# A change to a kernel

A Trainium2 kernel in raw Bass. Each change is traced through the code before it is run; then its result is given, and at the end why.

## The inputs

From the reference program:

~~~python
D_MODEL = 1024
BATCH = 1
SEQ = 128
DEPTH = 1
DEC_BATCH = 1
DEC_SEQ = 1024
PAST_LEN = 256
GRID_W = 64
D_MIX = D_MODEL
POOL_W = D_MIX // 2
POOL_WINDOWS = (2, 4, 8, 16)
N_POOL_GROUPS = 4
POOL_GROUP_DIM = POOL_W // N_POOL_GROUPS
MLSTM_W = D_MIX - POOL_W
MLSTM_HEADS = 4
MLSTM_HEAD_DIM = MLSTM_W // MLSTM_HEADS
QK_CONV_W = 3
CHUNK = 64
D_FF = 2816
N_GATE_COLS = 4 * MLSTM_HEADS
IN_COLS = POOL_W + 4 * MLSTM_W + N_GATE_COLS
ALPHA = (2.0 * DEPTH) ** 0.25
BETA = (8.0 * DEPTH) ** -0.25
LN_EPS = 1e-5
kernel_name = 'hybrid_pool_mlstm_diffusion_step'
_drawn_inputs = setup_inputs
def setup_inputs(seed: int = 0) -> dict:
    key = jax.random.key(seed)
    ks = jax.random.split(key, 26)
    f32 = jnp.float32
    def nrm(k, shape, s):
        return jax.random.normal(k, shape, f32) * s
    H, DH = MLSTM_HEADS, MLSTM_HEAD_DIM
    gate_base = jnp.array([0.0, 3.0, 0.0, 3.0], f32)[None, :, None]
    return {
        'x_prompt': nrm(ks[0], (BATCH, SEQ, D_MODEL), 1.0),
        'x_sample': nrm(ks[1], (DEC_BATCH, DEC_SEQ, D_MODEL), 1.0),
        'c': nrm(ks[2], (DEC_BATCH, D_MODEL), 1.0),
        'state_C': nrm(ks[3], (DEC_BATCH, DEPTH, 2, H, DH, DH), DH ** -0.5),
        'state_n': nrm(ks[4], (DEC_BATCH, DEPTH, 2, H, DH), 0.5),
        'state_m': nrm(ks[5], (DEC_BATCH, DEPTH, 2, H), 1.0),
        'c_ctx': nrm(ks[6], (D_MODEL,), 1.0),
        'w_ada': nrm(ks[7], (DEPTH, D_MODEL, 6 * D_MODEL), D_MODEL ** -0.5),
        'b_ada': nrm(ks[8], (DEPTH, 6 * D_MODEL), 0.02),
        'w_in': nrm(ks[9], (DEPTH, D_MODEL, IN_COLS), D_MODEL ** -0.5),
        'b_gates': (gate_base + nrm(ks[10], (DEPTH, 4, H), 0.5)).reshape(DEPTH, N_GATE_COLS),
        'w_qk_conv': nrm(ks[11], (DEPTH, QK_CONV_W, 2 * MLSTM_W), QK_CONV_W ** -0.5),
        'hn_g': 1.0 + nrm(ks[12], (DEPTH, MLSTM_W), 0.05),
        'w_pool': nrm(ks[13], (DEPTH, N_POOL_GROUPS, POOL_GROUP_DIM, POOL_GROUP_DIM), POOL_GROUP_DIM ** -0.5),
        'pool_scale': 1.0 + nrm(ks[14], (DEPTH, POOL_W), 0.05),
        'w_out': nrm(ks[15], (DEPTH, D_MIX, D_MODEL), BETA * D_MIX ** -0.5),
        'ln1_g': 1.0 + nrm(ks[16], (DEPTH, D_MODEL), 0.05),
        'ln1_b': nrm(ks[17], (DEPTH, D_MODEL), 0.02),
        'w_up': nrm(ks[18], (DEPTH, D_MODEL, 2 * D_FF), D_MODEL ** -0.5),
        'w_dw': nrm(ks[19], (DEPTH, 3, 3, D_FF), 1.0 / 3.0),
        'b_dw': nrm(ks[20], (DEPTH, D_FF), 0.02),
        'w_down': nrm(ks[21], (DEPTH, D_FF, D_MODEL), BETA * D_FF ** -0.5),
        'ln2_g': 1.0 + nrm(ks[22], (DEPTH, D_MODEL), 0.05),
        'ln2_b': nrm(ks[23], (DEPTH, D_MODEL), 0.02),
    }
def setup_inputs(seed=0):
    import zlib
    import numpy as np
    out = dict(_drawn_inputs(seed))
    spreads = {}
    factors = {'state_C': 8.0,
     'state_n': 8.0,
     'state_m': 8.0,
     'hn_g': 8.0,
     'pool_scale': 4.685,
     'ln1_b': 2.748,
     'b_dw': 8.0,
     'ln2_b': 2.913}
    for name, (base, spread) in spreads.items():
        noise = np.random.default_rng([zlib.crc32(name.encode()), seed]).standard_normal(out[name].shape)
        drawn = base * np.exp(spread * noise) if base else spread * noise
        out[name] = __import__('jax').numpy.asarray(drawn.astype(out[name].dtype))
    for name, factor in factors.items():
        out[name] = (out[name] * factor).astype(out[name].dtype)
    return out
~~~

## The kernel

This version passes the check below. Parts that the changes do not touch are left out, as marked.

~~~python
import concourse.bass as bass
from concourse import mybir
import numpy as np
from contextlib import ExitStack
F32 = mybir.dt.float32
F32R = mybir.dt.float32r
ALU = mybir.AluOpType
ACT = mybir.ActivationFunctionType
P = 128
DM = 1024
KT = DM // P
LAT, CTX = 1024, 128
T = LAT + CTX
NT = T // P
LT = NT - 1
# ... lines 16 to 21 left out
FF = 2816
FT = FF // P
# ... lines 24 to 27 left out
UC = 512
RAWN = 4
# ... lines 30 to 34 left out
U_UP = U_OUT + KT * 2
N_PLAIN = 2
U_S = U_UP + 4 * N_PLAIN
N_PROD = 7
N_BODY = 4
U_DOWN = U_S + N_PROD * (FT - N_PLAIN)
BODIES = (FT - N_PLAIN) // N_BODY
assert BODIES * N_BODY == FT - N_PLAIN and U_UP % 4 == 0 and U_DOWN % 4 == 0
TH = T // 2
TC = TH // 2
KF = FT // 2
KD = KF * 7
# ... lines 47 to 52 stand in the diff
AC = 512
AB = AC // P
KH = KT // 2
ADA1_BLOCKS = (2, 0, 3, 1)
# ... lines 57 to 60 left out
N_ADA2 = 3 * DM // AC
N_ADA3 = DM // AC
# ... lines 63 to 92 left out
def layer(nc, x_prompt, x_sample, c, state_C, state_n, state_m, c_ctx, w_ada, b_ada, w_in, b_gates,
          w_qk_conv, hn_g, w_pool, pool_scale, w_out, ln1_g, ln1_b, w_up, w_dw, b_dw, w_down,
          ln2_g, ln2_b, inv_count, y_prompt, y_sample, new_C, new_n, new_m, scan_rows, gate_rows, pool_out, x1_rows, u_rows, t_rows):
    with ExitStack() as stack, nc.allow_non_contiguous_dma(reason="normaliser column of the state, stabiliser rows"):
        def sem(name):
            return stack.enter_context(nc.semaphore(name))
        top = [(nc.sbuf_base + 63) // 64 * 64]
        def place(name, shape, at=None, dt=F32):
            size = 4 * int(np.prod(shape[1:]))
            if at is None:
                at = top[0]
                top[0] = (at + size + 31) // 32 * 32
            return nc.alloc_sbuf_tensor_at(name, shape, dt, offset=(at + 31) // 32 * 32)
# ... lines 106 to 158 left out
        top[0] = work_at + 16 * T
# ... lines 160 to 179 left out
        top[0] = tmp_at
        arow = place("arow", [2, 2, AC], tmp_at + 4 * 4 * AC + 8 * AC)
        aacc = place("aacc", [P, 2, AC], tmp_at)
        top[0] = tmp_at + 4 * 2 * AC
# ... lines 184 to 200 left out
        yt_last = place("yt_last", [P, DM], u_at)
        yt = place("yt", [P, 3, DM], u_at + big // 2)
        grows = place("grows", [P, 2, DM], u_at + big // 2 + 12 * DM)
        wo_v = place("wo_v", [P, 8, UC], u_at + big // 2 + 20 * DM, F32R)
        assert u_at + big // 2 + 20 * DM + 32 * UC <= hacc_at
        wo_h = place("wo_h", [P, NT, UC], hacc_at, F32R)
        tb = place("tb", [P, 2, DM], work_at)
        wo_w = place("wo_w", [P, 4, UC], work_at + 8 * DM, F32R)
        lnrows = place("lnrows", [P, 2, DM], cs_at + 16 * UC)
        wo_s = place("wo_s", [P, 12, UC], cs_at, F32R)
        assert cs_at + 48 * UC <= nc.sbuf_usable_end
        tf = place("tf", [P, 4, KH, TH], u_at)
        tlo = place("tlo", [P, 4, KH, TH], u_at, F32R)
# ... lines 214 to 220 stand in the diff
        xhi = place("xhi", [P, 2, UC], dt=F32R)
        xlo = place("xlo", [P, 2, UC], dt=F32R)
        assert top[0] <= nc.sbuf_usable_end, (top[0], nc.sbuf_usable_end)
# ... lines 224 to 232 left out
        u_raw = place("u_raw", [P, ARING, UX], M0 + row)
        w_raw = place("w_raw", [P, ARING, UC], M0 + big)
        v_raw = place("v_raw", [P, RAWN, UC], raw_at + 16 * UC)
        top[0] = u_at
        uhi = place("uhi", [P, ARING, UX], dt=F32R)
        dwhi = place("dwhi", [P, ARING, UC], dt=F32R)
        assert top[0] <= u_at + big // 2
        top[0] = u_at + big
# ... lines 241 to 278 left out
        first, second = slice(0, TH), slice(TH, T)
# ... lines 280 to 297 left out
        raw_in = [sem(f"raw_in{b}") for b in range(RAWN)]
        whi_ready, wlo_dve, wlo_pool, pe_unit = sem("whi_ready"), sem("wlo_dve"), sem("wlo_pool"), sem("pe_unit")
# ... lines 300 to 337 left out
        y_out = [sem(f"y_out{b}") for b in range(4)]
# ... lines 339 to 353 left out
        st_in, st_out, SI_0 = x_in[1], x_in[2], 16 * (NT // 3)
        st_step, SS_0 = tb_ready, NT
# ... lines 356 to 359 left out
        (xwhi_ready, xwlo_ready), XW_0 = (hn_ready, hrstd_ready), NT
        (t_formed, s_formed), F_0 = (hvar_ready, h_shifted), NT
# ... lines 362 to 364 left out
        def chain(engine, semaphore):
            count = [0]
            def link(ins):
                count[0] += 1
                ins.then_inc(semaphore, 1)
                engine.wait_ge(semaphore, count[0])
# ... lines 371 to 377 left out
        def times(b):
            return len(range(b, NT, 4))
# ... lines 380 to 405 left out
        D_U1, D_U2, D_S2, D_S1, D_S4, D_S3, D_U4 = range(7)
        SET = (0, 1, 0, 1, 1, 0, 0)
        TILE_OF = (LT, 4, 5, 6, 7, 0, 1, 2, 3)
# ... lines 409 to 414 stand in the diff
            return ((wlo_pool, U_OUT + 1 - U_LO + U_DOWN - U_UP + m + 1) if m < N_POOL_LO else
                    (wlo_dve, U_LO + 2 * KT - 1 + m - N_POOL_LO + 1))
        def u_index(p, j):
            return KF * {D_U1: 0, D_U2: 1, D_U4: 2}[p] + j
# ... lines 419 to 424 left out
        def u_landed(p, j):
            n = u_index(p, j)
            return u_in[n % ARING], UI_0[n % ARING] + 16 * (n // ARING + 1)
        def w_landed(m):
            return w_in_[m % ARING], WI_0[m % ARING] + 16 * (m // ARING + 1)
        def x_landed(p, j):
            n = x_index(p, j)
            return raw_in[n % RAWN], raw_done(n)
        def v_landed(p, j):
            n = v_index(p, j)
            return v_in[n % RAWN], VI_0[n % RAWN] + 16 * (n // RAWN + 1)
        def d_landed(n):
            return d_in[n % 4], DI_0[n % 4] + 16 * (n // 4 + 1)
        def u_source(p, j):
            if p in (D_U1, D_U2):
                return u_raw[:, u_index(p, j) % ARING, :]
            if p == D_U4:
# ... lines 442 to 448 stand in the diff
            return v_raw[:, v_index(p, j) % RAWN, :]
        def place_of(p, j):
            m = KF * p + j
            if p < D_S3:
                return m % ARING
            n = (m - KF * D_S3) % (2 * ARING)
            return (KF * D_S3 + n) % ARING if n < ARING else n
        def place_free(p, j):
            m = KF * p + j
            if p < D_S3 or m < KF * D_S3 + ARING:
                return U_DOWN + m - ARING + 1
            return U_DOWN + (KF * D_U2 + KF if m < KF * D_S3 + 2 * ARING else m - 2 * ARING + 1)
        def u_split(p, j):
            n = place_of(p, j)
            if n >= ARING:
                return xuhi[n - ARING][:, :], xulo[n - ARING][:, :]
            wide = UX if p in (D_U1, D_U2) else UC
            return uhi[:, n, 0:wide], ulo[:, n, 0:wide]
        def w_split(p, j):
            n = place_of(p, j)
            return (xdhi[n - ARING][:, :], xdlo[n - ARING][:, :]) if n >= ARING else (dwhi[:, n, :], dwlo[:, n, :])
# ... lines 470 to 475 left out
        def wait_raw_free(eng, n):
            if n >= RAWN:
                wait_lo(eng, n - RAWN)
# ... lines 479 to 482 left out
        def raw_done(r):
            return 16 * (U_S // RAWN + FT - N_PLAIN + r // RAWN + 1)
        def h_bank(ck):
            return 5 if ck < LT else 7
        def raw_wait(eng, n):
            eng.wait_ge(raw_in[n % RAWN], 16 * (n // RAWN + 1))
# ... lines 489 to 491 left out
        def _(sp):
# ... lines 493 to 504 left out
            def load_proj(n):
# ... lines 506 to 508 left out
                sp.dma_start(raw[:, n % RAWN, :].rearrange("p (k n) -> p k n", k=KH),
                             proj_v[:, half * KH:(half + 1) * KH, col:col + P]
                             ).then_inc(raw_in[n % RAWN], 16)
# ... lines 512 to 522 left out
            for j in range(2):
                sp.dma_start(rowsd[0:NTAP * FT // 2, j, :],
                             taps_v[j * NTAP * FT // 2:(j + 1) * NTAP * FT // 2, :]).then_inc(rowsd_in, 16)
# ... lines 526 to 583 left out
            def load_out(n):
# ... lines 585 to 587 left out
                sp.dma_start(raw[:, n % RAWN, :], w_out[0, k * P:(k + 1) * P, half * UC:(half + 1) * UC]
                             ).then_inc(raw_in[n % RAWN], 16)
# ... lines 590 to 597 left out
            def load_x(i):
                if i >= 4:
                    sp.wait_ge(y_out[i % 4], 16 * (i // 4))
                    sp.wait_ge(tb_ready, i - 3)
                sp.dma_start(yrow(i), x_rows(x_sample, x_prompt, TOK_ORDER[i])).then_inc(y_in[i % 4], 16)
            def store_x1(i):
                sp.wait_ge(x1_ready, i + 1)
                sp.dma_start(x1_rows[TOK_ORDER[i]], yrow(i)).then_inc(y_out[i % 4], 16)
# ... lines 606 to 630 left out
            def load_up(i, col):
                for q in range(4):
                    if i is None:
                        wait_raw_free(sp, U_UP + q)
                    else:
                        free, count = lo_ready(U_UP + q)
                        sp.wait_ge(free, 4 * i + (count - RAWN))
                    unit = up_v[:, (q % 2) * KT // 2:(q % 2 + 1) * KT // 2, bass.ds(col + (FF if q < 2 else 0), P)]
                    sp.dma_start(raw[:, q, :].rearrange("p (k n) -> p k n", k=KT // 2), unit).then_inc(raw_in[q], 16)
            def load_block(q, col, dst):
                unit = up_v[:, (q % 2) * KT // 2:(q % 2 + 1) * KT // 2, bass.ds(col + (FF if q < 2 else 0), P)]
                sp.dma_start(dst.rearrange("p (k n) -> p k n", k=KT // 2), unit).then_inc(raw_in[q], 16)
# ... lines 643 to 652 left out
            def store_u(i, par, count):
                sp.wait_ge(u_ready, count)
                sp.dma_start(u_rows[bass.ds(P * i, P), :], val[:, par, :]).then_inc(u_out[par], 16)
            def load_st(n):
                for half in range(2):
                    sp.dma_start(st[:, 2 * half:2 * half + 2, :].rearrange("p a n -> p (a n)"),
# ... lines 659 to 665 stand in the diff
                if jj == 0 and blk == 0:
                    sp.wait_ge(pe_unit, U_S)
                for q in (2, 0):
                    load_block(q, col, raw[:, q, :])
# ... lines 670 to 672 left out
                if blk is not None:
                    m = N_BODY * b + jj
                    sp.wait_ge(ada3_used, N_BODY * b + (jj + 1))
                    sp.dma_start(adaw2[:, :], w_ada[0, bass.ds(P * m - blk * DM, P), 5 * DM + blk * AC:5 * DM + (blk + 1) * AC]
# ... lines 677 to 690 stand in the diff
            for blk in range(N_ADA3):
                with sp.Fori(2 * blk, 2 * blk + 2) as b:
                    for jj in range(N_BODY):
                        up_loads(b, jj, blk)
            for jj in range(N_BODY - 1):
                up_loads(BODIES - 1, jj)
            def at(ready):
                sp.wait_ge(*ready)
# ... lines 699 to 702 left out
            def load_u(p, j):
                n = u_index(p, j)
                dst, done = u_raw[:, n % ARING, :], u_in[n % ARING]
                if p == D_U1 and j < ARING:
                    sp.wait_ge(pe_unit, U_DOWN - N_PROD + 1)
                    sp.wait_ge(pe_ada, N_ADA1 + N_ADA2 + 1)
                elif p == D_U1:
                    if j < ARING + N_POOL_LO:
                        at(ulo_count(j - ARING))
                    sp.wait_ge(s_formed, s_count("S3 ahead", j - ARING))
                elif p == D_U2:
                    at((s_formed, s_count("S3 ahead", j + KF - ARING)) if j < ARING else ulo_count(KF * D_U2 + j - ARING))
                else:
                    at(ulo_count(KF * D_U2 + j + KF - ARING if j < ARING else KF * D_U4 + j - ARING))
                if p == D_U4:
# ... lines 718 to 725 stand in the diff
                if p in (D_U1, D_U2, D_S4):
                    load_cols(dst, j + (0 if p == D_U1 else KF), int(p == D_S4), done)
                else:
                    sp.dma_start(dst, t_rows[T_ROW[p], P * j:P * (j + 1), :]).then_inc(done, 16)
            def load_x(p, j):
                n = x_index(p, j)
                if n >= RAWN:
                    sp.wait_ge(xwlo_ready, XW_0 + n - RAWN + 1)
                else:
                    at(lo_ready(U_DOWN - N_PROD + 3) if j == 1 else (wsum_ready, V_0 + 4 * (FT - N_PLAIN)))
                load_cols(raw[:, n % RAWN, :], j + (KF if p == D_U2 else 0), 1, raw_in[n % RAWN])
            def load_v(p, j):
                n = v_index(p, j)
                if n < RAWN:
                    sp.wait_ge(pe_unit, U_DOWN)
                elif p == D_U2:
                    sp.wait_ge(s_formed, s_count("S2", j - RAWN))
                elif p == D_S2:
                    sp.wait_ge(s_formed, s_count("S2", j + KF - RAWN) if j < RAWN else s_count("S4", j - RAWN))
                else:
                    sp.wait_ge(s_formed, s_count("S4", j + KF - RAWN) if j < RAWN else s_count("S3", j - RAWN))
                load_rows(v_raw[:, n % RAWN, :], j + (0 if p == D_S4 else KF), slice(UC, LAT) if p == D_S2 else slice(0, UC),
                          v_in[n % RAWN])
            def load_d(p, j):
                n = d_index(p, j)
                if p == D_U1:
                    sp.wait_ge(pe_unit, U_DOWN - 2 if j < 4 else U_DOWN)
# ... lines 753 to 760 left out
            def store_y(i):
                t = TILE_OF[i]
                sp.wait_ge(z_ready, i + 1)
                sp.dma_start(x_rows(y_sample, y_prompt, t), z[t][:, :]).then_inc(y_out[i % 4], 16)
            sp.wait_ge(growT_ready, 3)
            sp.dma_start(gate_rows, growT2[:, :]).then_inc(gate_out, 16)
            for par in both:
                sp.wait_ge(u_out[par], UO_0 + 16 * (FT // 2 - 2))
# ... lines 769 to 774 left out
            store_u(FT - 2, FT % 2, FT - 1)
            for j in range(4, KF):
# ... lines 777 to 780 left out
                if j == 7:
                    store_u(FT - 1, (FT - 1) % 2, FT)
            for par in both:
                sp.wait_ge(u_out[par], UO_0 + 16 * (FT // 2))
            for b in range(4):
                sp.wait_ge(y_out[b], 16 * times(b))
            for j in range(KF):
                load_u(D_U2, j)
# ... lines 789 to 795 stand in the diff
                sp.dma_start(lnrows2[:, row_, :], vector[0].partition_broadcast(P)).then_inc(ln_in, 16)
            for j in range(KF):
                load_w(D_S2, j)
# ... lines 799 to 809 left out
            for j in range(KF):
                load_w(D_S3, j)
            for j in range(KF):
                load_w(D_U4, j)
                load_u(D_U4, j)
# ... lines 815 to 820 left out
            for half in range(2):
                cols = slice(half * DM // 2, (half + 1) * DM // 2)
                sp.wait_ge(zl_ready, ZL_0 + half + 1)
                sp.dma_start(x_rows(y_sample, y_prompt, TILE_OF[NT - 1])[:, cols], z[TILE_OF[NT - 1]][:, cols]
                             ).then_inc(y_out[(NT - 1) % 4], 16)
            for b in range(4):
                sp.wait_ge(y_out[b], 16 * (2 * times(b) + (b == (NT - 1) % 4)))
            sp.wait_ge(state_out, 80)
        @block.tensor
        def _(pe):
# ... lines 831 to 885 left out
            def first_tiles(half, k):
                kk = half * KH + k
                pe.wait_ge(h1lo_ready, kk + 1)
                for tile in range(2):
# ... lines 890 to 898 left out
                    if k == KH - 1:
                        last.then_inc(pe_unit, 1)
# ... lines 901 to 959 left out
            def misc_job(job):
                _, h, part = job
# ... lines 962 to 969 left out
            def pool_job(j):
                g, part = divmod(j, 3)
# ... lines 972 to 976 left out
                mm(ps[:, 7, 0:GN], wpl[:, g, :], qk[:, H + g, grp(part)], start=True, stop=True).then_inc(pe_pool, 1)
            gate_transposes()
            for n in range(4, 2 * NPROJ):
# ... lines 980 to 983 left out
                for g in range(NG):
                    last = proj_group(n, bank + g, g)
                    if g == NG - 1:
                        last.then_inc(pe_unit, 1)
# ... lines 988 to 997 left out
            def o_unit(n, g):
# ... lines 999 to 1003 left out
                if g == NG - 1:
                    last.then_inc(pe_unit, 1)
# ... lines 1006 to 1158 left out
            for i in range(2, NT):
# ... lines 1160 to 1163 left out
                for j in range(2 * KT):
# ... lines 1165 to 1167 left out
                    if i == NT - 1:
                        last.then_inc(pe_unit, 1)
# ... lines 1170 to 1181 left out
            def first_group(part, n):
                g = GRP_ORDER[n]
                pe.wait_ge(h2lo_ready, GT * (n + 1))
                pe.wait_ge(out_used, (((7, 7, 8), (8, 9, 9))[part])[g])
                for q in (2 * part, 2 * part + 1):
                    wait_lo(pe, U_UP + q)
                    last = first_up(q, g)
                    if n == NG - 1:
                        last.then_inc(pe_unit, 1)
# ... lines 1191 to 1198 left out
            def plain_tile():
                for q in range(4):
# ... lines 1201 to 1211 left out
                    last.then_inc(pe_unit, 1)
            def seven(b, jj, aux=None):
                j, done = N_BODY * b, jj + 1
                for n, (bank, (b_hi, b_lo), _) in enumerate(PRODUCTS):
                    pe.wait_ge(wlo_pool, s_lo(b, jj, n))
                    if n == 0:
                        pe.wait_ge(g_out, j + (N_PLAIN + jj))
                    elif n == 1:
                        pe.wait_ge(val_copied, V_0 + N_PLAIN)
                        pe.wait_ge(c12_added, j + (A_0 + jj))
                    elif n == 2:
                        pe.wait_ge(x1_copied, j + (X_0 + done))
                    elif n == 4:
                        pe.wait_ge(x2_copied, j + (X_0 + done))
                    elif n == 5:
                        pe.wait_ge(x5_copied, j + (C_0 + done))
                    elif n == 6:
                        pe.wait_ge(c22_added, j + (C_0 + done))
                    if n in (1, 2):
                        pe.wait_ge(tlo_pool, L_0 + n)
                    elif n in (4, 6):
                        pe.wait_ge(tlo_dve, L_0 + 2)
                    if aux is not None and n == 5:
                        aux()
                    hi_w, lo_w = xslot(N_PROD * jj + n)
                    for c_ in range(2):
                        for k in range(KH):
                            ks, cols = slice(k * P, (k + 1) * P), slice(c_ * TC, (c_ + 1) * TC)
                            out = ps[:, bank + c_, 0:TC]
                            mm(out, hi_w[:, ks], b_hi[:, k, cols], start=(n < 2 and k == 0), stop=False, skip_group_check=True)
                            mm(out, hi_w[:, ks], b_lo[:, k, cols], start=False, stop=False, skip_group_check=True)
                            last = mm(out, lo_w[:, ks], b_hi[:, k, cols], start=False, stop=(k == KH - 1),
                                      skip_group_check=True)
                    last.then_inc(pe_unit, 1)
# ... lines 1246 to 1249 left out
            def ada3_cols():
                pe.wait_ge(g_out, FT - N_BODY + 1)
# ... lines 1252 to 1255 left out
            def gate_rows2():
                pe.wait_ge(g_out, FT - N_BODY + 3)
# ... lines 1258 to 1274 left out
            def ctx_mms(p, j):
                other = BANKS[1 - SET[p]]
                u = [x[:, UC:UX] for x in u_split(p, j)]
                if j == 0:
                    pe.wait_ge(*((val_copied, V_0 + FT) if p == D_U1 else (p_copied, PC_0 + 4)))
                three(ps[:, other[0], :], u, w_split(p, j), j == 0, j == KF - 1)
                n = x_index(p, j)
                pe.wait_ge(xwlo_ready, XW_0 + n + 1)
                last = three(ps[:, other[1], :], u, [x[:, :] for x in xw[n % ARING]], j == 0, j == KF - 1)
# ... lines 1284 to 1286 left out
            def bank_free(p, i):
                if p == D_U1:
                    pe.wait_ge(*((g_out, FT) if i < 2 else (c12_added, A_0 + FT - N_PLAIN)))
                elif p == D_U2:
                    pe.wait_ge(*((p_copied, PC_0 + i + 1) if i < 2 else (u_ready, FT)))
                elif p == D_S2:
                    pe.wait_ge(p_copied, PC_0 + (6 if i < 2 else 2) + i + 1)
                elif p == D_S1:
                    pe.wait_ge(down_used, 2 + i + 1)
                else:
# ... lines 1297 to 1303 stand in the diff
                for j in range(KF - N_TAIL if p == D_U4 else KF):
                    ready(p, j)
                    if ctx and j == KF - 1:
                        ctx_mms(p, j)
                    for i in order:
# ... lines 1309 to 1311 left out
                        if p in (D_S1, D_S3) and j == KF - 1 and i < H - 1:
# ... lines 1313 to 1315 left out
                    last.then_inc(pe_unit, 1)
            for i in range(H):
                for j in range(KF - N_TAIL, KF):
                    if i == 0:
                        ready(D_U4, j)
                    last = tile_mms(D_U4, j, i)
                last.then_inc(pe_zt, 1)
        @block.scalar
        def _(act):
            link = chain(act, act_chain)
            fn = nc.scalar.activation
            def hi(n):
                raw_wait(act, n)
                if n >= 2:
                    act.wait_ge(pe_unit, n - 1)
                fn(whi[:, n % 2, :], raw[:, n % RAWN, :], ACT.Copy).then_inc(whi_ready, 1)
# ... lines 1332 to 1401 left out
            def pool_tile_out(tile):
                act.wait_ge(pe_unit, tile + 3)
# ... lines 1404 to 1416 left out
            for n in range(4, 2 * NPROJ):
# ... lines 1418 to 1429 left out
                if n % 2:
                    tile = n // 2
                    act.wait_ge(pe_unit, n + 1)
# ... lines 1433 to 1493 left out
            def out_hi(j):
# ... lines 1495 to 1505 left out
                fn(oslot(j)[0], raw[:, j % RAWN, :], ACT.Copy).then_inc(whi_ready, 1)
# ... lines 1507 to 1518 left out
            for s in range(NSTEP):
                if s in O_TILE:
                    act.wait_ge(pe_unit, U_C + 2 * O_TILE[s] + 2)
# ... lines 1522 to 1581 left out
            for t in range(2, NT):
                if t == NT - 2:
                    for q in range(4):
                        raw_wait(act, U_UP + q)
                        act.wait_ge(pe_unit, U_OUT + q + 1)
                        fn(oslot(q)[0], raw[:, q, :], ACT.Copy).then_inc(whi_ready, 1)
# ... lines 1588 to 1604 left out
            def plain_hi(n, free):
                raw_wait(act, n)
                act.wait_ge(pe_unit, free)
                fn(whi[:, n % 2, :], raw[:, n % 4, :], ACT.Copy).then_inc(whi_ready, 1)
# ... lines 1609 to 1611 left out
            def s_hi(b, jj, n):
# ... lines 1613 to 1615 left out
                else:
                    act.wait_ge(raw_in[q], 16 * N_BODY * b + 16 * (U_S // RAWN + jj + 1))
                act.wait_ge(pe_unit, s_unit(b, jj, n) - 3)
                fn(xslot(N_PROD * jj + n)[0], block_of(jj, n), ACT.Copy).then_inc(whi_ready, 1)
            def formed(b, jj, n):
                act.wait_ge(pe_unit, s_unit(b, jj, n) + 1)
# ... lines 1622 to 1626 left out
            def u_hi(p, j):
                m = KF * p + j
                if p in (D_U1, D_U2, D_U4):
                    act.wait_ge(*u_landed(p, j))
                else:
                    act.wait_ge(s_formed, s_count({D_S2: "S2", D_S1: "S1", D_S4: "S4", D_S3: "S3"}[p], j))
                act.wait_ge(pe_unit, max(place_free(p, j), U_DOWN - 4))
                if KF * D_S3 + ARING <= m < KF * D_S3 + 2 * ARING:
# ... lines 1635 to 1644 stand in the diff
                act.wait_ge(*x_landed(p, j))
                act.wait_ge(pe_unit, U_DOWN + max(n - 3, -1))
# ... lines 1647 to 1653 stand in the diff
            def copy_first(i):
                act.wait_ge(pe_unit, U_DOWN + KF)
                fn(z[i][:, 0:UC], ps[:, BANKS[0][i], :], ACT.Copy).then_inc(p_copied, 1)
            def seed(i):
# ... lines 1658 to 1660 left out
            def copy_u2(i):
                act.wait_ge(pe_unit, U_DOWN + KF * (D_S2 + 1))
                fn(z[H + i][:, UC:DM], ps[:, BANKS[0][i], :], ACT.Copy).then_inc(p_copied, 1)
            def copy_at_end(p, i):
                if i < H - 1:
                    act.wait_ge(pe_zt, N_ZT + (2 if p == D_S1 else 5) + i + 1)
                else:
                    act.wait_ge(pe_unit, U_DOWN + KF * (p + 1))
# ... lines 1669 to 1675 stand in the diff
                fn(ps[:, PB:PB + 2, 0:TC], ps[:, PA:PA + 2, 0:TC], ACT.Copy).then_inc(x1_copied, 1)
                s_hi(b, jj, 4)
                formed(b, jj, 1)
                act.wait_ge(u_ready, j + (N_PLAIN + jj - 1))
                act.wait_ge(u_out[par], 8 * j + (UO_0 + 16 * (1 + jj // 2)))
                fn(halves(val[:, par, second]), ps[:, PC:PC + 2, 0:TC], ACT.Copy).then_inc(x5_copied, 1)
                s_hi(b, jj, 5)
                formed(b, jj, 2)
# ... lines 1684 to 1689 stand in the diff
                if end:
                    both_hi(D_U1, 0)
                else:
                    next_hi(b, jj, 0)
                gelu(j + (N_PLAIN + jj - 1))
                if end:
                    both_hi(D_U1, 1)
                else:
                    next_hi(b, jj, 1)
                    next_hi(b, jj, 2)
                if aux is not None:
                    aux()
                act.wait_ge(c12_added, j + (A_0 + jj + 1))
                acc_init(j + (N_PLAIN + jj), par)
                if end:
                    xw_hi(D_U1, 0)
                formed(b, jj, 6)
                fn(halves(val[:, par, first]), ps[:, PB:PB + 2, 0:TC], ACT.Copy).then_inc(val_copied, 1)
                if end:
                    xw_hi(D_U1, 1)
                else:
                    next_hi(b, jj, 3)
            act.wait_ge(pe_unit, U_UP + 2)
# ... lines 1713 to 1717 left out
            act.wait_ge(pe_unit, U_UP + 4)
# ... lines 1719 to 1724 left out
            act.wait_ge(pe_unit, U_UP + 6)
            fn(wide(gs[:, 1, :]), ps[:, 0:3, 0:GN], ACT.Copy).then_inc(g_out, 1)
            act.wait_ge(pe_unit, U_S - 1)
            s_hi(0, 0, 0)
            gelu(0)
            act.wait_ge(pe_unit, U_S)
            s_hi(0, 0, 1)
            fn(wide(val[:, 1, :]), ps[:, 3:6, 0:GN], ACT.Copy).then_inc(val_copied, 1)
            for n in range(2, 4):
                s_hi(0, 0, n)
            t_hi(2)
            act.wait_ge(g_out, 2)
# ... lines 1737 to 1743 stand in the diff
            for jj in range(N_BODY):
                seven(BODIES - 1, jj, jj == N_BODY - 1, grow_evac if jj == 2 else None)
            for j in range(2, KF):
                both_hi(D_U1, j)
                xw_hi(D_U1, j)
                if j == 6:
                    gelu(FT - 1)
# ... lines 1751 to 1782 left out
        def _(pool):
# ... lines 1784 to 1788 left out
            def sub_hi(out, full, hi_part):
                return nc.gpsimd.tensor_tensor(out, full, hi_part.bitcast(F32), ALU.subtract)
# ... lines 1791 to 1797 left out
            sub_hi(wg2[:, :, NGATE:G2], wgr[:, :, :], wg2[:, :, 0:NGATE]).then_inc(wglo_ready, 1)
# ... lines 1799 to 1801 left out
            for g, win in enumerate(WINDOWS):
# ... lines 1803 to 1841 left out
                for lv in range(1, steps + 1):
                    ext = win // 2 - (1 << (lv - 1))
                    back, ahead = (1, 0) if lv == 1 else (1 << (lv - 2), 1 << (lv - 2))
                    at = 8 - ext
# ... lines 1846 to 1859 left out
            def po_lo(j):
# ... lines 1861 to 1864 left out
                sub_hi(polo[:, r, :], po[:, :], pohi[:, r, :]).then_inc(polo_ready, 1)
            def lo(n):
                pool.wait_ge(whi_ready, n + 1)
                sub_hi(wlo[:, n % 2, :], raw[:, n % RAWN, :], whi[:, n % 2, :]).then_inc(wlo_pool, 1)
# ... lines 1869 to 1890 left out
            for s in range(NSTEP):
                if s in O_HI and O_HI[s] != U_OUT:
                    lo(O_HI[s])
                if s == LT - 1:
                    for r in range(3):
                        pool.wait_ge(po_out[r], 32 * 4)
                    pool.wait_ge(pe_unit, U_OUT - 1)
# ... lines 1898 to 1912 left out
            def mix_lo(n):
# ... lines 1914 to 1916 left out
                sub_hi(mixlo[:, H:2 * H, grp(g)], qk[:, 0:H, grp(g)], mixhi[:, H:2 * H, grp(g)]).then_inc(mixlo_ready, 1)
# ... lines 1918 to 1920 left out
            def lo_up(q):
                pool.wait_ge(whi_ready, U_UP + q + 1)
                hi_w, lo_w = oslot(q)
                sub_hi(lo_w, raw[:, q, :], hi_w).then_inc(wlo_pool, 1)
# ... lines 1925 to 1940 left out
            def t_lo(q):
# ... lines 1942 to 1944 left out
                sub_hi(tlo[:, q, :, :], tf[:, q, :, :], thi[:, q, :, :]).then_inc(tlo_pool, 1)
            def s_sum(b, jj, q):
                def landed(slot):
                    pool.wait_ge(raw_in[slot], 16 * N_BODY * b + 16 * (U_S // RAWN + jj + 1))
# ... lines 1949 to 1953 left out
                if q == 0:
# ... lines 1955 to 1957 left out
                    args = (raw[:, 2, :], a22, ALU.add)
                elif q == 1:
# ... lines 1960 to 1962 left out
                    args = (wsum[:, 0, :], raw[:, 0, :], ALU.subtract)
                elif q == 2:
                    raw_lo_done(4)
                    args = (raw[:, 0, :], raw[:, 2, :], ALU.subtract)
                else:
# ... lines 1968 to 1970 left out
                    args = (raw[:, 1, :], wsum[:, 1, :], ALU.subtract)
                tt(wsum[:, q, :], *args).then_inc(wsum_ready, 1)
            def s_low(b, jj, n):
                pool.wait_ge(whi_ready, s_unit(b, jj, n) + 1)
                hi_w, lo_w = xslot(N_PROD * jj + n)
                sub_hi(lo_w, block_of(jj, n), hi_w).then_inc(wlo_pool, 1)
            def ahead(b, jj):
# ... lines 1978 to 1993 stand in the diff
                sub_hi(lo_u, u_source(D_U1, j), hi_u).then_inc(uslo_first, 1)
            def w_lo(j):
                pool.wait_ge(whi_ready, U_DOWN + j + 1)
                hi_w, lo_w = w_split(D_U1, j)
                sub_hi(lo_w, w_source(D_U1, j), hi_w).then_inc(wlo_pool, 1)
            def xw_lo(p, j):
                n = x_index(p, j)
                pool.wait_ge(xwhi_ready, XW_0 + n + 1)
                hi_w, lo_w = xw[n % ARING]
                sub_hi(lo_w[:, :], x_part(p, j), hi_w[:, :]).then_inc(xwlo_ready, 1)
# ... lines 2004 to 2010 left out
            with pool.Fori(0, BODIES - 1) as b:
                for jj in range(N_BODY):
                    for n in range(4, N_PROD):
# ... lines 2014 to 2019 stand in the diff
                        ahead(b + 1, 0)
            for jj in range(N_BODY):
# ... lines 2022 to 2028 stand in the diff
                u_lo(j)
                w_lo(j)
                xw_lo(D_U1, j)
# ... lines 2032 to 2038 left out
        def _(dve):
# ... lines 2040 to 2055 left out
            def normalise(out, buf, slot, ready, count):
                dve.wait_ge(ready, count)
# ... lines 2058 to 2080 left out
            def lo(n):
                dve.wait_ge(whi_ready, n + 1)
                tt(wlo[:, n % 2, :], raw[:, n % RAWN, :], whi[:, n % 2, :].bitcast(F32), ALU.subtract).then_inc(wlo_dve, 1)
# ... lines 2084 to 2162 left out
            def gate_chain3():
# ... lines 2164 to 2167 left out
                for d in both:
                    first = 0 if d == 0 else LT - 1
# ... lines 2170 to 2329 left out
            def out_lo(j):
                dve.wait_ge(whi_ready, U_OUT + j + 1)
# ... lines 2332 to 2334 left out
                tt(lo_w, raw[:, j % RAWN, :], hi_w.bitcast(F32), ALU.subtract).then_inc(wlo_dve, 1)
# ... lines 2336 to 2390 left out
            def res1(t):
                if t < NT - 1:
                    dve.wait_ge(pe_zt, t + 1)
                else:
                    dve.wait_ge(pe_unit, U_UP)
# ... lines 2396 to 2446 left out
            for b in range(4):
                dve.wait_ge(y_out[b], 16 * times(b))
# ... lines 2449 to 2472 left out
            def conv(i, par, between=None):
                def step(ins, m):
# ... lines 2475 to 2493 left out
            def load_taps(i):
                v.tensor_copy(taps[:, 0:NTAP], dwc[:, :].rearrange("p (t f) -> p t f", f=FT)[:, :, bass.ds(i, 1)])
                v.tensor_copy(taps[:, NTAP:NTAP + 1], colv[:, bass.ds(i + V_BDW, 1)]).then_inc(conv_step, 1)
# ... lines 2497 to 2501 left out
            def ada3(b, jj, blk):
# ... lines 2503 to 2506 left out
                v.tensor_copy(cpair[:, 1:2], colv[:, bass.ds(m + (V_CC + jj - blk * KT), 1)]).then_inc(ada3_step, 1)
# ... lines 2508 to 2514 left out
            def seven(b, jj, blk=None):
                j, par = N_BODY * b, jj % 2
                i = j + (N_PLAIN + jj)
                conv(j + (N_PLAIN + jj - 1), 1 - par)
                if blk is not None:
                    ada3(b, jj, blk)
                dve.wait_ge(pe_unit, s_unit(b, jj, 4) + 1)
                dve.wait_ge(x5_copied, j + (C_0 + jj + 1))
                c22 = two(val[:, par, second])
                tt(c22, c22, ps[:, PB:PB + 2, 0:TC], ALU.add).then_inc(c22_added, 1)
                u_make(j + (N_PLAIN + jj - 1), 1 - par)
                load_taps(i)
                dve.wait_ge(pe_unit, s_unit(b, jj, 5) + 1)
                dve.wait_ge(x2_copied, j + (X_0 + jj + 1))
                tt(two(gs[:, par, second]), two(x2[:, :]), ps[:, PC:PC + 2, 0:TC], ALU.add).then_inc(c12_added, 1)
# ... lines 2530 to 2541 left out
            dve.wait_ge(pe_unit, U_S)
# ... lines 2543 to 2546 left out
            for blk in range(N_ADA3):
                with dve.Fori(2 * blk, 2 * blk + 2) as b:
                    for jj in range(N_BODY):
                        seven(b, jj, blk)
            for jj in range(N_BODY):
                seven(BODIES - 1, jj)
# ... lines 2553 to 2556 left out
            def u_lo(p, j):
                m = KF * p + j
                dve.wait_ge(ushi_ready, m + 1)
# ... lines 2560 to 2574 stand in the diff
                if j < 4:
                    dve.wait_ge(wlo_pool, s_lo(BODIES - 1, N_BODY - 1, N_PROD - 1))
                tt(su2[j][:, :], u_raw[:, u_index(D_U1, j) % ARING, 0:UC], su[j][:, :], ALU.subtract).then_inc(s_formed, 1)
            def s1_s2(j):
# ... lines 2579 to 2582 left out
            def s4(j):
                dve.wait_ge(*v_landed(D_S2, j))
                dve.wait_ge(*ulo_count(KF * D_S2 + j))
# ... lines 2586 to 2595 left out
            def c11(i):
                dve.wait_ge(pe_unit, U_DOWN + KF * (D_U2 + 1))
                dve.wait_ge(p_copied, PC_0 + 2 + i + 1)
                tt(z[H + i][:, 0:UC], z[i][:, 0:UC], ps[:, BANKS[1][i], :], ALU.add).then_inc(down_used, 1)
            def c12(i):
                dve.wait_ge(pe_unit, U_DOWN + KF * (D_S4 + 1))
# ... lines 2602 to 2608 left out
            def part(i, half):
# ... lines 2610 to 2626 left out
                if i:
                    dve.wait_ge(y_in[(i - 1) % 4], 16 * (times((i - 1) % 4) + (i - 1) // 4 + 1))
# ... lines 2629 to 2657 left out
            dve.wait_ge(u_ready, FT)
# ... lines 2659 to 2737 left out
_OUTS = [(1, CTX, DM), (1, LAT, DM), (1, 1, 2, H, P, P), (1, 1, 2, H, P), (1, 1, 2, H)]
# ... lines 2739 to 2743 left out
def kernel(**inputs):
# ... lines 2745 to 2747 left out
    arrays, args = {}, []
    for name in _INS + ["inv_count"]:
        a = inverse_counts() if name == "inv_count" else np.ascontiguousarray(inputs[name])
        arrays[f"in_{name}"] = a
        args.append(nc.dram_tensor(f"in_{name}", a.shape, F32, kind="ExternalInput").ap())
    for i, shape in enumerate(_OUTS):
        args.append(nc.dram_tensor(f"out_{i}", shape, F32, kind="ExternalOutput").ap())
    args.append(nc.dram_tensor("scan_rows", (2, P, P), F32).ap())
    args.append(nc.dram_tensor("gate_rows", (2 * KT, P), F32).ap())
# ... lines 2757 to 2763 stand in the diff
~~~

## The check

Each version is built for the chip and then run in the instruction-level simulator with its race detector on. The run must end, and the outputs must be finite and agree with the reference within bounds. A version can fail by a data race, a semaphore race, a deadlock, NaN or inf, wrong values, a read of memory that it has not written, or a refusal by the build. The simulator fills memory that was never written with NaN and refuses most reads of bytes that still belong to an earlier tile. The race detector takes semaphore waits and drains, with what follows from them, as order. Queue order serves between TensorE's matmuls and transposes, except in the row-tile case below; on another engine it does not order a compute instruction's write after an earlier compute instruction's read, whatever the distance. It also counts as data races, when nothing orders them, two engines on one PSUM bank and 32-partition quadrant, reads included; two matmuls from different row tiles of one tiling mode into one bank and quadrant; and two Pool instructions in which different Q7 cores both read or both write the same 16 partitions, the cores being counted from each operand's start partition. A wait on an engine's compute instruction covers its earlier compute instructions. Most reads of SBUF or PSUM bytes last written under another tensor's name are refused, padding included.

## Change 1, to the kernel above

~~~diff
--- before.py
+++ after.py
@@ -47,6 +47,7 @@
 ARING = 4
 N_POOL_LO = 4
 N_TAIL = 4
+N_SPLIT = 8
 UX = UC + P
 V_C, V_CC, V_BADA, V_HN, V_PS, V_CONV, V_BDW, V_N, NV = 0, 8, 16, 64, 68, 72, 96, 118, 126
 A_SH1, A_SC1, A_G1, A_SH2, A_SC2, A_G2 = (KT * i for i in range(6))
@@ -214,7 +215,9 @@
         thi = place("thi", [P, 4, KH, TH], u_at + big, F32R)
         top[0] = u_at + 2 * big
         gs = place("gs", [P, 2, T])
+        st_at = top[0]
         st = place("st", [P, 4, UC])
+        st_r = place("st_r", [P, 4, UC], st_at, F32R)
         val = place("val", [P, 2, T])
         sum_at = top[0]
         wsum = place("wsum", [P, 4, UC])
@@ -409,6 +412,19 @@
         T_ROW = {D_S1: 0, D_S3: 1, D_U4: 2, D_S2: 3}
         def s_count(name, j):
             return F_0 + {"S3 ahead": j, "S1": KF + 2 * j, "S2": KF + 2 * j + 1, "S4": 3 * KF + j, "S3": 4 * KF + j}[name] + 1
+        def presplit(p, j):
+            return p in (D_S3, D_U4) and j < N_SPLIT
+        def w_index(p, j):
+            if p < D_S3:
+                return KF * p + j
+            return KF * D_S3 + (KF - N_SPLIT) * (p - D_S3) + j - N_SPLIT
+        def t_number(p, j):
+            return N_SPLIT * (p - D_S3) + j
+        def t_landed(s):
+            r = s % RAWN
+            return raw_in[r], raw_done(2 * KF - 1 - (2 * KF - 1 - r) % RAWN) + 32 * (s // RAWN + 1)
+        def t_done(n):
+            return SI_0 + (32 * n if n <= N_SPLIT else 32 * N_SPLIT + 16 * (n - N_SPLIT))
         def ulo_count(m):
             return (uslo_first, m + 1) if m < N_POOL_LO else (uslo_ready, m - N_POOL_LO + 1)
         def wlo_count(m):
@@ -442,7 +458,7 @@
                 return u_raw[:, u_index(p, j) % ARING, 0:UC]
             return (su if p in (D_S1, D_S3) else su2)[j][:, :]
         def w_source(p, j):
-            return w_raw[:, (KF * p + j) % ARING, :]
+            return w_raw[:, w_index(p, j) % ARING, :]
         def x_part(p, j):
             return raw[:, x_index(p, j) % RAWN, :]
         def v_part(p, j):
@@ -659,7 +675,10 @@
                                  w_down[0, bass.ds(P * n + half * KF * P, P), :]).then_inc(st_in, 16)
             def store_st(n, count):
                 sp.wait_ge(t_formed, count)
-                sp.dma_start(t_rows[:, bass.ds(P * n, P), :].rearrange("k p n -> p k n"), st[:, :, :]).then_inc(st_out, 16)
+                sp.dma_start(t_rows[0:4, bass.ds(P * n, P), :].rearrange("k p n -> p k n"), st[:, :, :]).then_inc(st_out, 16)
+            def store_split(n, count):
+                sp.wait_ge(t_formed, count)
+                sp.dma_start(t_rows[4:8, bass.ds(P * n, P), :].rearrange("k p n -> p k n"), st[:, :, :]).then_inc(st_out, 16)
             def up_loads(b, jj, blk=None):
                 col = N_BODY * P * b + P * (N_PLAIN + jj + 1)
                 sp.wait_ge(wsum_ready, 4 * N_BODY * b + (V_0 + 4 * jj + 3))
@@ -677,14 +696,16 @@
                                  ).then_inc(ada3_in, 16)
                 store_u(N_BODY * b + (N_PLAIN + jj - 1), (jj + 1) % 2, N_BODY * b + (N_PLAIN + jj))
                 if blk is None:
-                    store_st(2 * b + jj, F_0 + 2 * b + jj + 1)
+                    n = 2 * b + jj
+                    store_st(n, F_0 + N_SPLIT + n + 1)
                     if jj < 2:
-                        sp.wait_ge(st_out, SI_0 + 16 * (2 * b + jj + 1))
-                        load_st(2 * b + jj + 1)
+                        sp.wait_ge(st_out, t_done(n + 1))
+                        load_st(n + 1)
                 elif jj % 2 == 0:
-                    store_st(2 * b + jj // 2, 2 * b + (F_0 + jj // 2 + 1))
-                else:
-                    sp.wait_ge(st_out, 32 * b + (SI_0 + 16 * (jj // 2 + 1)))
+                    store_st(2 * b + jj // 2, 4 * b + (F_0 + jj + 1))
+                else:
+                    store_split(2 * b + jj // 2, 4 * b + (F_0 + jj + 1))
+                    sp.wait_ge(st_out, 64 * b + (SI_0 + 32 * (jj // 2 + 1)))
                     load_st(2 * b + (jj // 2 + 1))
             store_u(0, 0, 1)
             load_st(0)
@@ -718,8 +739,24 @@
                     load_rows(dst[:, 0:UC], KF + j, slice(0, UC), done)
                 else:
                     load_rows(dst, j + (KF if p == D_U2 else 0), slice(UC, T), done)
+            def load_split(p, j):
+                n, s = KF * p + j - KF * D_S3, t_number(p, j)
+                if s >= RAWN:
+                    at(t_landed(s - RAWN))
+                else:
+                    sp.wait_ge(xwlo_ready, XW_0 + 2 * KF)
+                sp.wait_ge(pe_unit, place_free(p, j))
+                if ARING <= n < 2 * ARING:
+                    at(ulo_count(KF * D_S3 - 1))
+                    sp.wait_ge(y_out[0], 16 * (times(0) + 1))
+                first = 4 if p == D_S3 else 7
+                for part, step in zip(w_split(p, j), (0, 1 if p == D_S3 else -1)):
+                    sp.dma_start(part.bitcast(F32), t_rows[first + step, P * j:P * (j + 1), :]).then_inc(raw_in[s % RAWN], 16)
             def load_w(p, j):
-                m = KF * p + j
+                if presplit(p, j):
+                    load_split(p, j)
+                    return
+                m = w_index(p, j)
                 dst, done = w_raw[:, m % ARING, :], w_in_[m % ARING]
                 if m >= ARING:
                     at(wlo_count(m - ARING))
@@ -789,7 +826,7 @@
                 load_w(D_U2, j)
                 load_x(D_U2, j)
                 load_v(D_U2, j)
-            sp.wait_ge(st_out, SI_0 + 16 * KF)
+            sp.wait_ge(st_out, t_done(KF))
             sp.wait_ge(gate_out, 16)
             load_gate_rows(sp, grows2, grows_in)
             for row_, vector in enumerate((ln2_g, ln2_b)):
@@ -1297,7 +1334,7 @@
                     pe.wait_ge(p_copied, PC_0 + {D_S4: 12, D_S3: 8, D_U4: 16}[p] + i + 1)
             def ready(p, j):
                 pe.wait_ge(*ulo_count(KF * p + j))
-                pe.wait_ge(*wlo_count(KF * p + j))
+                pe.wait_ge(*(t_landed(t_number(p, j)) if presplit(p, j) else wlo_count(w_index(p, j))))
             for p in range(7):
                 ctx = p in (D_U1, D_U2)
                 order = (2, 3, 0, 1) if p in (D_U2, D_S2) else (0, 1, 2, 3)
@@ -1635,10 +1672,8 @@
                     act.wait_ge(*ulo_count(KF * D_S3 - 1))
                 fn(u_split(p, j)[0], u_source(p, j), ACT.Copy).then_inc(ushi_ready, 1)
             def w_hi(p, j):
-                m = KF * p + j
-                act.wait_ge(*w_landed(m))
-                if KF * D_S3 + ARING <= m < KF * D_S3 + 2 * ARING:
-                    act.wait_ge(xwlo_ready, XW_0 + 2 * KF)
+                act.wait_ge(*w_landed(w_index(p, j)))
+                act.wait_ge(pe_unit, max(place_free(p, j), U_DOWN - 4))
                 fn(w_split(p, j)[0], w_source(p, j), ACT.Copy).then_inc(whi_ready, 1)
             def xw_hi(p, j):
                 n = x_index(p, j)
@@ -1647,7 +1682,8 @@
                 fn(xw[n % ARING][0][:, :], x_part(p, j), ACT.Copy).then_inc(xwhi_ready, 1)
             def both_hi(p, j):
                 u_hi(p, j)
-                w_hi(p, j)
+                if not presplit(p, j):
+                    w_hi(p, j)
             def copy_ctx(half):
                 act.wait_ge(pe_zt, N_ZT + 1)
                 fn(z[LT][:, half * UC:(half + 1) * UC], ps[:, BANKS[1][half], :], ACT.Copy).then_inc(p_copied, 1)
@@ -1669,7 +1705,12 @@
                 if p == D_S3:
                     act.wait_ge(down_used, 2 + i + 1)
                 fn(z[i][:, UC:DM] if p == D_S1 else z[i][:, 0:UC], ps[:, BANKS[SET[p]][i], :], ACT.Copy).then_inc(p_copied, 1)
-            def seven(b, jj, end=False, aux=None):
+            def t_split(b, n):
+                act.wait_ge(t_formed, 4 * b + (F_0 + 2 * n + 1))
+                act.wait_ge(st_out, 64 * b + (SI_0 + 32 * n + 16))
+                fn(st_r[:, 0, :], st[:, 1, :], ACT.Copy).then_inc(st_step, 1)
+                fn(st_r[:, 3, :], st[:, 2, :], ACT.Copy).then_inc(st_step, 1)
+            def seven(b, jj, end=False, aux=None, split=False):
                 j, par = N_BODY * b, jj % 2
                 formed(b, jj, 0)
                 act.wait_ge(val_copied, j + (V_0 + N_PLAIN + jj))
@@ -1684,6 +1725,8 @@
                 act.wait_ge(c12_added, j + (A_0 + jj))
                 fn(halves(x2[:, :]), ps[:, PB:PB + 2, 0:TC], ACT.Copy).then_inc(x2_copied, 1)
                 s_hi(b, jj, 6)
+                if split:
+                    t_split(b, jj // 2)
                 formed(b, jj, 3)
                 act.wait_ge(conv_ready, j + (N_PLAIN + jj - 1))
                 fn(halves(gs[:, par, first]), ps[:, PA:PA + 2, 0:TC], ACT.Copy).then_inc(g_out, 1)
@@ -1737,7 +1780,7 @@
             acc_init(1, 1)
             with act.Fori(0, BODIES - 1) as b:
                 for jj in range(N_BODY):
-                    seven(b, jj)
+                    seven(b, jj, split=jj % 2 == 1)
             def grow_evac():
                 act.wait_ge(pe_grows, 3)
                 fn(growT2[:, :], ps[0:2 * KT, 0, AUX:AUX + P], ACT.Copy).then_inc(growT_ready, 1)
@@ -1978,16 +2021,22 @@
                 for n in range(4):
                     s_sum(b, jj, n)
                     s_low(b, jj, n)
-            def t_parts(b, n):
+            def t_parts(b, n, ends=False):
+                past, loads = (N_SPLIT * 6 + 3 * n, 32 * (N_SPLIT + n + 1)) if ends else (12 * b + 6 * n, 64 * b + 32 * (n + 1))
                 def step(ins, m):
                     ins.then_inc(st_step, 1)
-                    pool.wait_ge(st_step, 6 * b + (SS_0 + 3 * n + m))
+                    pool.wait_ge(st_step, past + (SS_0 + m))
                 w11, w12, w21, w22 = [st[:, q, :] for q in range(4)]
-                pool.wait_ge(st_in, 64 * b + (SI_0 + 32 * (n + 1)))
+                pool.wait_ge(st_in, loads + SI_0)
                 step(tt(w11, w12, w11, ALU.subtract), 1)
                 step(tt(w12, w22, w12, ALU.subtract), 2)
                 step(tt(w22, w22, w11, ALU.subtract), 3)
                 tt(w21, w21, w22, ALU.subtract).then_inc(t_formed, 1)
+            def t_low(b, n):
+                pool.wait_ge(st_step, 12 * b + (SS_0 + 6 * n + 5))
+                sub_hi(st_r[:, 1, :], st[:, 1, :], st_r[:, 0, :]).then_inc(st_step, 1)
+                pool.wait_ge(st_step, 12 * b + (SS_0 + 6 * n + 6))
+                sub_hi(st_r[:, 2, :], st[:, 2, :], st_r[:, 3, :]).then_inc(t_formed, 1)
             def u_lo(j):
                 pool.wait_ge(ushi_ready, j + 1)
                 hi_u, lo_u = u_split(D_U1, j)
@@ -2014,6 +2063,8 @@
                         s_low(b, jj, n)
                     if jj % 2 == 0:
                         t_parts(b, jj // 2)
+                    else:
+                        t_low(b, jj // 2)
                     if jj < N_BODY - 1:
                         ahead(b, jj + 1)
                     else:
@@ -2022,7 +2073,7 @@
                 for n in range(4, N_PROD):
                     s_low(BODIES - 1, jj, n)
                 if jj < 3:
-                    t_parts(BODIES - 1, jj)
+                    t_parts(BODIES - 1, jj, ends=True)
                 if jj < N_BODY - 1:
                     ahead(BODIES - 1, jj + 1)
             for j in range(N_POOL_LO):
@@ -2560,15 +2611,13 @@
                 hi_u, lo_u = u_split(p, j)
                 tt(lo_u, u_source(p, j), hi_u.bitcast(F32), ALU.subtract).then_inc(uslo_ready, 1)
             def w_lo(p, j):
-                m = KF * p + j
-                dve.wait_ge(whi_ready, U_DOWN + m + 1)
-                if m >= KF * D_S3 + ARING:
-                    dve.wait_ge(y_out[0], 16 * (times(0) + 1))
+                dve.wait_ge(whi_ready, U_DOWN + w_index(p, j) + 1)
                 hi_w, lo_w = w_split(p, j)
                 tt(lo_w, w_source(p, j), hi_w.bitcast(F32), ALU.subtract).then_inc(wlo_dve, 1)
             def both_lo(p, j):
                 u_lo(p, j)
-                w_lo(p, j)
+                if not presplit(p, j):
+                    w_lo(p, j)
             def s3_ahead(j):
                 dve.wait_ge(*u_landed(D_U1, j))
                 dve.wait_ge(*d_landed(d_index(D_U1, j)))
@@ -2757,7 +2806,7 @@
     args.append(nc.dram_tensor("pool_out", (2, P, H, T), F32).ap())
     args.append(nc.dram_tensor("x1_rows", (NT, P, DM), F32).ap())
     args.append(nc.dram_tensor("u_rows", (FT * P, T), F32).ap())
-    args.append(nc.dram_tensor("t_rows", (4, FT * P // 2, DM // 2), F32).ap())
+    args.append(nc.dram_tensor("t_rows", (8, FT * P // 2, DM // 2), F32).ap())
     layer(nc, *args)
     r = _run(nc, [arrays], core_ids=[0])
     return tuple(r.results[0][f"out_{i}"] for i in range(len(_OUTS)))
~~~

### Trace

**Step 1. The hunks.**
- `N_SPLIT = 8`.
- `st_r`: a new F32R tensor on the same bytes as `st`.
- `presplit`, `w_index`, `t_number`, `t_landed` (`raw_in`), `t_done` (`st_out`).
- `w_source` picks its slot by `w_index`.
- `store_st` writes `t_rows[0:4]`; the new `store_split` writes `t_rows[4:8]` from `st`.
- `up_loads`: new `t_formed` and `st_out` counts.
- `load_split`: DMAs into `w_split(p, j)` through `bitcast(F32)`, counted on `raw_in`.
- The final `st_out` wait becomes `t_done(KF)`.
- PE `ready` waits on `t_landed` for presplit units.
- ACT `w_hi`: the `xwlo_ready` wait goes, a `pe_unit` wait comes; `both_hi` skips presplit units.
- ACT `t_split` writes `st_r[:, 0]` and `st_r[:, 3]` on odd `jj`.
- Pool `t_parts` is recounted; `t_low` writes `st_r[:, 1]` and `st_r[:, 2]`.
- DVE `w_lo` loses its `y_out[0]` wait; `both_lo` skips presplit units.
- `t_rows` grows to 8 planes.

**Step 2. Constants.** FT = 22, KF = 11, BODIES = 5, D_S3 = 5, D_U4 = 6. The loops run b = 0..3 with two blocks each, giving 8 split blocks. Blocks 8, 9 and 10 come in the tail. `st_r` is placed with `at` given, so `top` does not move and SBUF use is unchanged.

**Step 3. `t_formed`.** Does each wait meet the intended increment?
- Per body Pool increments four times: `t_parts` n gives 4b+2n+1, `t_low` n gives 4b+2n+2.
- SP waits for `4 * b + (F_0 + jj + 1)`: b=0 gives 1, 2, 3, 4; b=3, jj=3 gives 16.
- ACT waits for 4b+2n+1, the `t_parts` increment.
- Tail: `F_0 + N_SPLIT + n + 1` with n = 8, 9, 10 gives 17, 18, 19, matching three more `t_parts`.

The counts agree at both ends.

**Step 4. `st_step`.** Each split block has 3 Pool steps, 2 ACT copies and 1 Pool subtraction, 6 in all.
- b=0, n=0: Pool waits 1, 2, 3; ACT raises it to 4 and 5; `t_low` waits 5, then 6.
- b=3, n=1: past = 42, ending at 48, which equals `N_SPLIT * 6` for the tail.
- ACT's increments follow its `t_formed` wait, and that increment sits behind Pool's wait for 3. No ACT increment can stand in for a Pool step.
- The wait for 5 needs both ACT copies.

**Step 5. `st_out` and `st_in`.**
- ACT waits `64 * b + (SI_0 + 32 * n + 16)`, the completion of `store_st`. `store_split` is held by `t_formed` from `t_low`, which follows `t_split`, so only `store_st` can fill that count.
- That wait also orders the overwrite of planes 0 and 3 after the DMA read. Pool's writes to planes 1 and 2 inherit the order through `st_step`.
- SP waits for 32(n+1) before `load_st`.
- Tail: `t_done` gives 272, 288 and 304 = 256 + 3·16.
- `st_in` loads: 64b+32(n+1) ends at 256; the tail waits 288, 320, 352, the values the old expression gave at b = 4.

These accesses are all ordered.

**Step 6. Names on the `st` bytes.** Who last wrote each plane, and under which name, at each read? Block 0:
- `load_st` and `t_parts` write all four planes as `st`. `store_st` reads `st`.
- `fn(st_r[:, 0, :], st[:, 1, :], ...)` and `fn(st_r[:, 3, :], st[:, 2, :], ...)` read planes 1 and 2, still written as `st`. Planes 0 and 3 are now last written as `st_r`.
- `sub_hi(st_r[:, 1, :], st[:, 1, :], st_r[:, 0, :])` reads each operand under its writer's name, then leaves plane 1 as `st_r`. The second `sub_hi` does the same for plane 2.
- `store_split` then issues `dma_start(t_rows[4:8, ...], st[:, :, :])`. Its source is `st`, while all four planes were last written under `st_r`.

No line between `t_low` and this DMA writes `st`: `load_st` comes after it, behind the `st_out` wait. The check refuses most reads of bytes last written under another tensor's name. The alias `tf`/`tlo` differs in the printed lines: `t_lo` reads `tf` before writing `tlo`. This read happens at b=0, jj=1 on every schedule.

**Step 7. Is that point reached?**
- ACT's `t_split(0, 0)` needs `store_st(0)`. SP issues it in `up_loads(0, 0)` after `ada3_used` ≥ 1, which DVE raises before its loops, and `u_ready` ≥ 2, from DVE's `seven(0, 0)`, which needs ACT and Pool work of jj=0 only.
- Pool's `t_low` follows `s_low(b, jj, 6)`; ACT runs `t_split` right after `s_hi(b, jj, 6)`, ahead of anything that needs Pool's `ahead`.
- `store_split` waits only for `t_low`.

No cycle blocks the way to the read of step 6.

**Step 8. Legality of new operands.** ACT and Pool write SBUF only, all operands starting at partition 0, so each Q7 core stays on its own 16 partitions. The Trainium skill, "DMA: Bandwidth & Descriptors", states that a float32r destination always casts and that casting belongs to the GpSimd queue. `load_split` runs on SP but gives `part.bitcast(F32)` against an F32 source, so the dtypes match. Whether the build accepts an F32R matmul operand filled through an F32 view, the Trainium skill does not say; this stays open.

**Step 9. Planes and indices.** `T_ROW` gives S3 plane 1 and U4 plane 2. Row 4 holds hi of plane 1, row 5 its lo; row 7 holds hi of plane 2, row 6 its lo. `first = 4` with step +1 and `first = 7` with step −1 pick (hi, lo) correctly. `w_index` gives 55..57 for S3 j = 8..10 and 58..60 for U4, contiguous after 54, so `w_landed`, `whi_ready` and `wlo_count` stay in sequence.

**Step 10. `t_landed`.** The last x load per slot is 20, 21, 18, 19 for r = 0..3, out of indices 0..21. Each split adds 32. The first four wait `xwlo_ready` for all 22 x loads. Later ones wait `t_landed(s - RAWN)` on SP before adding increments, so the value PE waits for already means both halves landed. `place_free` guards the destination.

**Step 11. Removed waits.** The `xwlo_ready` and `y_out[0]` waits guarded the first use of places 4..7. Those uses are S3 j = 4..7, now in `load_split`: SP passed `xwlo_ready` at s < 4 and waits `y_out[0]` for n in 4..7. The remaining `w_hi` units use places 3, 0, 1 (S3) and 2, 4, 5 (U4, m = 74..76). For m = 75, `place_free` is U_DOWN+68, covering unit 67, the previous user of place 4; `w_lo` inherits this through `whi_ready`. The lines that issue `store_y(0)` are left out.

**Step 12. Weighing.** The semaphore counts, plane order and removed waits close. One fault is certain from the printed lines: `store_split` reads `st[:, :, :]` after `t_split` and `t_low` rewrote every plane as `st_r`, first at b=0, jj=1. The F32 view of an F32R operand is only a possible build refusal, with no rule to support it. The forecast is that the simulator refuses that read as bytes belonging to another tensor.

Verdict before the run: it reads memory that it has not written, or goes out of bounds (chance of passing: 7 in 100).

### Result

The version read memory that it had not written, or went out of bounds.

~~~text
RuntimeError: Attempt to read data for sbuf tensor st_143 (id: 100) accessed memory that's potentially conflicting with
  - st_r_144 (line 106, 
~~~

## Trying a fix

Step 6 found it: the message's reader `st_143` is `st` in `store_split`, and `st_r_144` names the last writer; the message is cut after "line 106,". The DMA source has to carry the writer's name, with dtype F32 to match `t_rows`.

~~~diff
--- before.py
+++ after.py
@@ -679,5 +679,5 @@
             def store_split(n, count):
                 sp.wait_ge(t_formed, count)
-                sp.dma_start(t_rows[4:8, bass.ds(P * n, P), :].rearrange("k p n -> p k n"), st[:, :, :]).then_inc(st_out, 16)
+                sp.dma_start(t_rows[4:8, bass.ds(P * n, P), :].rearrange("k p n -> p k n"), st_r[:, :, :].bitcast(F32)).then_inc(st_out, 16)
             def up_loads(b, jj, blk=None):
                 col = N_BODY * P * b + P * (N_PLAIN + jj + 1)
~~~

All four planes are last written as `st_r` when `store_split` runs, so its source now carries the right name; the next `load_st` writes them as `st` before anything reads them. Bytes, counts and space stay the same, and `load_split` already uses `bitcast(F32)`. The risk is a fault hidden so far in the unreached phases: `load_split` waits for places 4 to 7, or their first writers. The counts traced hold, so a pass is more likely than not. Chance of passing: 77 in 100.

The patched version passed the check.

The pass confirms that the read under `st` was the only thing refused. The patched version was not run on a chip. The patch only quiets the check: the DMA moves the same bytes as the same dtype to the same planes, behind the same `t_formed` wait. It adds no order and gives up no overlap or part of the change. The printed lines show no other place that reads `st` or `st_r` under the wrong name.

## Why change 1 failed

The deciding rule is the check's own: most reads of bytes last written under another tensor's name are refused. Before the change `load_st`, `t_parts` and `store_st` all used the name `st`, so no read could meet another name there.

By the code only the checker objects. The `t_formed` increment that releases `store_split` sits on the fourth write and follows the wait for `st_step` at SS_0 + 6 in the first block, which covers the other three writes. The data was in place under either name. The program was not run on a chip.

The trace in hindsight. Step 6 decided the case and holds: it listed the last writer's name for each plane. The open doubt of step 8 is settled for the build and the simulator as far as `load_split`'s DMAs go, since the patched version keeps `part.bitcast(F32)` there; on a chip it was not run. The pass also bears out the counts of steps 3 to 5 and 9 to 11. Left-out lines carried parts of step 6 (the start of `t_lo`), step 7 (DVE's `ada3` and `u_make`), step 10 (`x_index`, taken as 0..21) and step 11 (the call of `store_y(0)`, which the step flagged).

To carry over. When a change lays a second tensor over an existing buffer, whatever its dtype, list for each later read, DMA sources included, the name that last wrote those bytes; under this check most reads have to use that name, with a bitcast where the dtype must match the other side.
